# A change to a kernel

A Trainium2 kernel in raw Bass. Each change is traced through the code before it is run; then its result is given, and at the end why.

## The inputs

From the reference program:

~~~python
D_MODEL = 1024
BATCH = 1
SEQ = 512
DEPTH = 2
N_META = 16
BLOCK_Q = 128
MIX_WIDTH = D_MODEL // 2
V_HEAD_DIM = 64
MLA_HEADS = MIX_WIDTH // V_HEAD_DIM
QK_NOPE_DIM = 64
QK_ROPE_DIM = 32
QK_HEAD_DIM = QK_NOPE_DIM + QK_ROPE_DIM
Q_LORA_RANK = 3 * D_MODEL // 8
KV_LORA_RANK = D_MODEL // 4
ROPE_BASE = 10000.0
CONV_WIDTH = MIX_WIDTH
CONV_K = 3
S5_WIDTH = MIX_WIDTH
S5_GROUP = 16
S5_GROUPS = S5_WIDTH // S5_GROUP
S5_STATE = 64
N_BRANCH = 3
D_FF = 128 * ((8 * D_MODEL // 3 + 127) // 128)
ALPHA = (2.0 * DEPTH) ** 0.25
BETA = (8.0 * DEPTH) ** -0.25
LN_EPS = 1e-5
RMS_EPS = 1e-6
IN_SPLITS = (Q_LORA_RANK, KV_LORA_RANK, QK_ROPE_DIM, CONV_WIDTH, CONV_WIDTH, CONV_WIDTH, S5_WIDTH, N_BRANCH * D_MODEL)
D_IN = sum(IN_SPLITS)
kernel_name = "hybrid_mla_shortconv_s5_deepnorm_macaron"
~~~

The reference program's inputs, by name, type and shape:

~~~text
x: float32 [1, 512, 1024]
meta: float32 [16, 1024]
ffn1_w_gate: float32 [2, 1024, 2816]
ffn1_w_up: float32 [2, 1024, 2816]
ffn1_w_down: float32 [2, 2816, 1024]
ln1_g: float32 [2, 1024]
ln1_b: float32 [2, 1024]
w_in: float32 [2, 1024, 5792]
mla_q_norm_g: float32 [2, 384]
mla_w_uq: float32 [2, 384, 768]
mla_kv_norm_g: float32 [2, 256]
mla_w_ukv: float32 [2, 256, 1024]
mla_w_o: float32 [2, 512, 1024]
conv_w: float32 [2, 3, 512]
conv_b: float32 [2, 512]
conv_w_out: float32 [2, 512, 1024]
s5_a_re: float32 [2, 32, 64]
s5_a_im: float32 [2, 32, 64]
s5_log_dt: float32 [2, 32]
s5_b_re: float32 [2, 32, 64, 16]
s5_b_im: float32 [2, 32, 64, 16]
s5_c_re: float32 [2, 32, 16, 64]
s5_c_im: float32 [2, 32, 16, 64]
s5_d: float32 [2, 32, 16]
s5_w_glu: float32 [2, 512, 512]
s5_b_glu: float32 [2, 512]
s5_w_out: float32 [2, 512, 1024]
w_o: float32 [2, 1024, 1024]
ln2_g: float32 [2, 1024]
ln2_b: float32 [2, 1024]
ffn2_w_gate: float32 [2, 1024, 2816]
ffn2_w_up: float32 [2, 1024, 2816]
ffn2_w_down: float32 [2, 2816, 1024]
ln3_g: float32 [2, 1024]
ln3_b: float32 [2, 1024]
~~~

## The kernel

This version passes the check below. Parts that the changes do not touch are left out, as marked.

~~~python
import numpy as np
import concourse.bass as bass
from concourse import mybir
from contextlib import ExitStack
P = 128
D_MODEL, SEQ, DEPTH, N_META = 1024, 512, 2, 16
L = SEQ + N_META
HALF = L // 2
TB = 3
TOK = HALF // TB
SUM_AT = 272
MIX = D_MODEL // 2
HEADS, NOPE, ROPE, VDIM = 8, 64, 32, 64
QKD = NOPE + ROPE
QR, KVR = 3 * D_MODEL // 8, D_MODEL // 4
CONV_K = 3
GROUP, GROUPS, STATE = 16, 32, 64
D_FF = P * ((8 * D_MODEL // 3 + P - 1) // P)
ALPHA = (2.0 * DEPTH) ** 0.25
LN_EPS, RMS_EPS = 1e-5, 1e-6
KD, NF, MT = D_MODEL // P, D_FF // P, MIX // P
TC = 8
# ... lines 23 to 30 stand in the diff
C_KR = QR + KVR
C_XBAR = C_KR + ROPE
C_B = C_XBAR + MIX
C_C = C_B + MIX
C_U = C_C + MIX
C_G = C_U + MIX
KR_AT = 64
SLOTS = 4
RAW = 2
STATES_AT = 8
AHEAD = SLOTS - 1
PARTS = [(0, 6), (6, 8), (14, 8)]
PART_AT = [sum(2 * nf + KD for _, nf in PARTS[:n]) for n in range(len(PARTS))]
FFN_CH = 2 * NF + len(PARTS) * KD
WHOLE = KD // 2
FFN_TAKES = (len(PARTS) - 1) * KD + WHOLE
TAKES = 2 * FFN_TAKES + WHOLE
HALF_BANK = [(0, 2, 1, 3), (0, 2, 0, 2)]
V_BANK = [6, 7, 4, 5, 0]
WARM = 30
B_FFN1 = 0
B_M1 = B_FFN1 + FFN_CH
N_M1 = 10
B_CONV = B_M1 + N_M1
B_V = B_CONV + 3 * MT
B_GLU = B_V + 2
B_HEAD = B_GLU + MT
B_MERGE = B_HEAD + 4 * HEADS
B_WO = B_MERGE + 4 * KD
B_FFN2 = B_WO + KD
CH = B_FFN2 + FFN_CH
assert CH % SLOTS == 0 and not (B_M1 | B_HEAD | B_MERGE | B_WO | B_FFN2) % SLOTS
# ... lines 63 to 71 left out
PC_QG, PC_KG = 48, 51
# ... lines 73 to 102 left out
def build(nc, t):
    f32, f32r = mybir.dt.float32, mybir.dt.float32r
    ALU, ACT, AX = mybir.AluOpType, mybir.ActivationFunctionType, mybir.AxisListType
    ds = bass.ds
    ctx = ExitStack()
    with ctx:
        UNIT = L * 4
        base = (nc.sbuf_base + 31) // 32 * 32
        ctx.enter_context(nc.sbuf_tensor("arena", [P, ARENA_WORDS], f32))
# ... lines 112 to 129 left out
        U = lambda k: m0 + k * UNIT
        stat, stat_off = new("stat", [P, 5, L])
        ident, _ = new("ident", [P, P])
# ... lines 133 to 147 left out
        small, _ = new("softmax_cols", [P, 4, 2 * NQ])
        assert top[0] <= base + ARENA_WORDS * 4, top[0]
        end = lambda words: U(52) - 4 * words
        cl_at = end(TC * 2 * 512)
# ... lines 152 to 157 left out
        lfS = at("s5_in_states", [P, 2, PAIRS, GROUP, TC], f32, end(2 * PAIRS * GROUP * TC))
# ... lines 159 to 162 left out
        X = at("s5_state", [P, 2, PAIRS, NC], f32, U(4))
# ... lines 164 to 169 left out
        kvl = at("ckv_lo", [P, 2 * L + P], f32r, U(19))
        kvf = at("ckv_raw", [P, 2, L], f32, U(19))
        kvo = U(19) + (2 * L + P) * 4
        decays = at("s5_decays", [P, PAIRS, NC], f32, kvo)
        kvh = at("ckv_hi", [P, 2 * L + P], f32r, kvo)
        cqh = at("cq_hi", [P, 3, L], f32r, U(24))
        back = at("s5_back", [P, 4, HALF], f32, U(10))
        K = at("s5_toeplitz", [P, MT, TC, P], f32, lfT_at)
        yh = at("s5_y_hi", [P, MT, L], f32r, U(41))
        yl = at("s5_y_lo", [P, MT, L], f32r, U(45))
        mh = at("mix_hi", [P, KD, L], f32r, U(36))
        ml = at("mix_lo", [P, KD, L], f32r, U(0))
        mlf = at("mix_rest", [P, KD, L], f32, U(0))
        sh = at("s5_hi", [P, MT, L], f32r, U(8))
        oh = at("att_hi", [P, MT, L], f32r, U(12))
        sl = at("s5_lo", [P, MT, L], f32r, U(28))
        slf = at("s5_rest", [P, MT, L], f32, U(28))
        ol = at("att_lo", [P, MT, L], f32r, U(32))
        olf = at("att_rest", [P, MT, L], f32, U(32))
        V = at("v", [P, NQ, HEADS * VDIM], f32, U(36))
        PT = at("probs_T", [P, NQ, L], f32, U(41))
        pr = at("probs", [P, 2, L], f32, U(46))
        qT = at("q", [P, 2, L], f32, U(48))
        kT = at("k", [P, 2, L], f32, U(50))
        vb = at("v_head", [P, 2, NQ, VDIM], f32, stat_off + 3 * UNIT)
        conv_u = at("conv_u", [P, L + 2], f32, stat_off + UNIT)
        s5p = at("s5_params", [P, 12, PAIRS], f32, stat_off)
        tmp = at("s5_tmp", [P, 4, 512], f32, stat_off)
        ghf, yhf, ohf, shf, mhf = (v.bitcast(f32) for v in (gh, yh, oh, sh, mh))
        kvh3, kvl3 = (v[:, 0:2 * L].rearrange("p (k t) -> p k t", k=2) for v in (kvh, kvl))
        ps = ctx.enter_context(nc.psum_tensor("ps", [P, 8, 512], f32))
# ... lines 201 to 206 stand in the diff
        w_rounded, w_split, chunk_done = sem("w_rounded"), sem("w_split"), sem("chunk_done")
        const_in, out_written = sem("const_in"), sem("out_written")
        x_ready = [sem("x_ready_a"), sem("x_ready_b")]
        z_half = [sem("z_half_a"), sem("z_half_b")]
        half_done, ln_dev, ln_root = sem("half_done"), sem("ln_dev"), sem("ln_root")
        ln_out = [sem("ln_out_a"), sem("ln_out_b")]
        pair_in = [sem(f"pair_in{k}") for k in range(KD // 2)]
        rest_in = [sem(f"rest_in{k}") for k in range(2)]
        par_in, s5p_in, b_in, c_in = sem("par_in"), sem("s5p_in"), sem("b_in"), sem("c_in")
        dve_step, passed = sem("dve_step"), sem("passed")
        silu_done, hid_done = sem("silu_done"), sem("hid_done")
        z_taken, ln_sums, ln_stat = sem("z_taken"), sem("ln_sums"), sem("ln_stat")
        ln_square = sem("ln_square")
        ln_mean, ln_var, ln_scaled, ln_hi = sem("ln_mean"), sem("ln_var"), sem("ln_scaled"), sem("ln_hi")
        ln_wide = sem("ln_wide")
        dt_done, trig_in, trig_done, s5_half = sem("dt_done"), sem("trig_in"), sem("trig_done"), sem("s5_half")
        m1_taken, lf_ready, lf_turned, lf_taken, cl_ready, f_ready = (
            sem("m1_taken"), sem("lf_ready"), sem("lf_turned"), sem("lf_taken"), sem("cl_ready"), sem("f_ready"))
        kr_taken = sem("kr_taken")
        u_stacked, rms_taken = sem("u_stacked"), sem("rms_taken")
        f_taken, scan_done, conv_taken, conv_hi, conv_done = (sem("f_taken"), sem("scan_done"), sem("conv_taken"),
                                                              sem("conv_hi_done"), sem("conv_done"))
        rms_sums, rms_stat, rms_sd, rms_scaled, rms_hi, lat_ready = (
            sem("rms_sums"), sem("rms_stat"), sem("rms_sd"), sem("rms_scaled"), sem("rms_hi"),
            sem("lat_ready"))
        k_zero, k_ready, k_taken, y_ready, y_taken, gelu_done, yh_done, y_split = (
            sem("k_zero"), sem("k_ready"), sem("k_taken"), sem("y_ready"), sem("y_taken"), sem("gelu_done"),
            sem("yh_done"), sem("y_split"))
        glu_sig, glu_out = sem("glu_sig"), sem("glu_out")
        kr_done, kr_set, v_done, v_taken = sem("kr_done"), sem("kr_set"), sem("v_done"), sem("v_taken")
        q_copied, k_copied, q_turned, q_ready, vb_done = (sem("q_copied"), sem("k_copied"), sem("q_turned"),
                                                          sem("q_ready"), sem("vb_done"))
        w_swapped, conv_sig, conv_mul = sem("w_swapped"), sem("conv_sig"), sem("conv_mul")
        s_split, o_split = sem("s_split"), sem("o_split")
        s_done, nb_ready, p_exp, p_ready, t_done, pt_done, pv_done, o_done = (
            sem("s_done"), sem("nb_ready"), sem("p_exp"), sem("p_ready"), sem("t_done"), sem("pt_done"),
# ... lines 243 to 250 left out
        def loop(eng, start, end):
            eng.sem_inc(passed, 1)
            return eng.Fori(start, end)
# ... lines 254 to 258 left out
        def _(sp):
            def load(l, c, it_chunks, ncols, src, k):
                wait_apart(sp, w_split, l * CH + it_chunks + (c + 1))
                dst = w_raw[:, c % RAW, 0:ncols].rearrange("p (k m) -> p k m", k=k)
                sp.dma_start(dst, src).then_inc(w_loaded[c % RAW], 16)
            def rows(w, l, r0, nk, c0, nm):
                return w[ds(l, 1), r0:r0 + nk * P, ds(c0, nm)].rearrange("a (k p) m -> p (a k) m", p=P)
            def load_q(l, c, it_chunks, h):
                wait_apart(sp, w_split, l * CH + it_chunks + (c + 1))
                dst = w_raw[:, c % RAW, 0:3 * P].rearrange("p (k m) -> p k m", k=3)
                uq, rot = t["mla_w_uq"], ROPE // 2
                sp.dma_start(dst[:, :, 0:QKD], rows(uq, l, 0, 3, h * QKD, QKD)).then_inc(w_loaded[c % RAW], 16)
                for n in range(2):
                    sp.dma_start(dst[:, :, QKD + n * rot:QKD + (n + 1) * rot],
                                 rows(uq, l, 0, 3, h * QKD + (NOPE + (1 - n) * rot), rot)).then_inc(w_swapped, 16)
            def load_kr(l, c):
                wait_apart(sp, w_split, l * CH + (c + 1))
                dst = w_raw[:, c % RAW, 0:8 * P].rearrange("p (k m) -> p k m", k=KD)
                w_in, rot, at_ = t["w_in"], ROPE // 2, KR_AT + ROPE
                sp.dma_start(dst[:, :, 0:at_], rows(w_in, l, 0, KD, C_KR - KR_AT, at_)).then_inc(w_loaded[c % RAW], 16)
                for n in range(2):
                    sp.dma_start(dst[:, :, at_ + n * rot:at_ + (n + 1) * rot],
# ... lines 281 to 291 left out
            with sp.Fori(0, DEPTH) as l:
# ... lines 293 to 301 left out
                for k in range(2):
                    src = w_v[ds(l, 1), k * P:(k + 1) * P, :, 1, :].rearrange("a p h d -> (a p) h d")
                    load(l, B_V + k, 0, HEADS * VDIM, src, HEADS)
# ... lines 305 to 326 left out
            for h, t0 in enumerate((N_META, HALF)):
                t1 = (h + 1) * HALF
# ... lines 329 to 378 left out
        def _(pe):
            pe.sem_inc(chunk_done, SLOTS)
            pe.sem_inc(t_done, 2)
# ... lines 382 to 385 left out
            def product(out, c, k0, hi, lo, n_tiles, first, last, m=P, at=0, split=None, halves=(0, 1), behind_first=None):
                s = c % SLOTS
                for n, (w, x) in enumerate(((w_hi, hi), (w_hi, lo), (w_lo, hi))):
# ... lines 389 to 392 left out
                    for k in range(n_tiles):
                        cols = slice((at + k) * m, (at + k + 1) * m)
                        for h in halves:
                            ins = nc.tensor.matmul(out[0:m, h], w[:, s, cols], x[:, k0 + k, HALVES[h]],
                                                   start=first and k == 0 and n == 0,
                                                   stop=last and k == n_tiles - 1 and n == 2)
                return ins
            def by_tiles(l, outs, c, hi, lo, ready, n0, nk=KD, halves=(0, 1), free=(), at_tile=None, then=None):
                for k in range(nk):
                    if k == at_tile:
                        then()
                    for j, out in enumerate(outs):
# ... lines 405 to 410 left out
                        for n, (w, x) in enumerate(((w_hi, hi), (w_hi, lo), (w_lo, hi))):
                            if k == 0 and n == 2:
                                split_ready(l, c + j)
                            for h in halves:
                                ins = nc.tensor.matmul(out[:, h], w[:, (c + j) % SLOTS, k * P:(k + 1) * P],
                                                       x[:, k, HALVES[h]],
                                                       start=k == 0 and n == 0, stop=k == nk - 1 and n == 2)
                        if k == nk - 1 and 1 in halves:
# ... lines 419 to 432 left out
            def sum_over_features(src, out, start=True, stop=True):
                for h in range(2):
                    ins = nc.tensor.matmul(out[:, h], ones[:], src[:, h * HALF:(h + 1) * HALF], start=start, stop=stop)
# ... lines 436 to 440 left out
            def layer_norm_sums(n, h):
                pe.wait_ge(ln_sums, n * 3 + (h + 3))
                for src, bank in ((stat[:, 1], 4 + h), (stat[:, 2], 6 + h)):
                    for j in range(TB):
                        t0 = h * HALF + j * TOK
                        ins = nc.tensor.matmul(ps[0:TOK, bank, SUM_AT + j:SUM_AT + j + 1], src[:, t0:t0 + TOK],
                                               ones[:, 0:1], start=True, stop=True)
                    ins.then_inc(ln_stat, 1)
            def spread(h, src, bank):
                for j in range(TB):
                    ins = nc.tensor.matmul(ps[:, bank, j * TOK:(j + 1) * TOK],
                                           src[0:TOK, h, j:j + 1].to_broadcast([TOK, P]), ident[0:TOK, 0:TOK],
# ... lines 453 to 461 left out
            def last_tiles(l, which, c, hi, lo, nk):
                n = l * 3 + which
                t0 = takes_at(l, which, (len(PARTS) - 1) * (which != 1))
                for h in range(2):
                    for d in range(WHOLE, KD):
# ... lines 467 to 471 left out
                        bank = HALF_BANK[h][d - WHOLE]
                        s = (c + d) % SLOTS
                        for p, (w, x) in enumerate(((w_hi, hi), (w_hi, lo), (w_lo, hi))):
# ... lines 475 to 478 left out
                            for k in range(nk):
                                ins = nc.tensor.matmul(ps[:, bank, 0:HALF], w[:, s, k * P:(k + 1) * P],
                                                       x[:, k, HALVES[h]], start=p == 0 and k == 0,
                                                       stop=p == 2 and k == nk - 1)
# ... lines 483 to 536 left out
            def turn_inputs(l, n):
# ... lines 538 to 542 left out
                for k in range(4):
                    ins = nc.tensor.transpose(ps[:, 4 + n % 4, k * P:(k + 1) * P],
                                              lfS[:, n % 2, 4 * (n // 2) + k].rearrange("p h s -> p (h s)"),
                                              ident[:])
# ... lines 547 to 559 left out
            def s5_states_in(l):
                pe.wait_ge(u_stacked, l * 128 + 128)
                pe.wait_ge(lf_taken, l * 8 + 8)
                for m in range(MT):
                    pe.wait_ge(m1_taken, l * (N_M1 - 1) + (STATES_AT + m + 1))
                    for ri in range(2):
                        for q in range(4):
                            for g in range(2):
                                p = 4 * m + q
                                ins = nc.tensor.matmul(ps[64 * g:64 * g + 64, 2 * m + ri, q * NC:(q + 1) * NC],
# ... lines 570 to 594 left out
            def s5_toeplitz(l):
                pe.wait_ge(cl_ready, l + 1)
                for m in range(MT):
                    for q in range(4):
                        p = 4 * m + q
                        for ri in range(2):
                            ins = nc.tensor.matmul(ps[32 * q:32 * q + 32, 2 + m, 0:TC * 32],
# ... lines 602 to 605 left out
            def s5_outputs(l):
# ... lines 607 to 609 left out
                for m in range(MT):
# ... lines 611 to 613 left out
                    for j in range(TC):
                        for bank, (lo, up) in enumerate(((0, 4), (4, 8))):
# ... lines 616 to 618 left out
                            nc.tensor.matmul(ps[:, a + bank, (s0 - lo) * NC:4 * NC], K[:, m, j, :],
                                             ug[:, s0 - j:up - j, m, :], start=j == 0, stop=False,
                                             skip_group_check=True)
                    for s in range(TC):
                        for ri in range(2):
                            for q in range(4):
                                p = 4 * m + q
                                ins = nc.tensor.matmul(
                                    ps[32 * q:32 * q + 32, a + s // 4, (s % 4) * NC:(s % 4 + 1) * NC],
                                    cl[:, s, ri, p * 32:(p + 1) * 32], X[:, ri, p, :],
                                    start=False, stop=ri == 1, skip_group_check=True)
                    ins.then_inc(y_ready, 1)
            def glu(l):
                by_tiles(l, [pair(MT - 1 - m) for m in range(MT)], B_GLU, yh, yl, y_split, l * MT, nk=MT,
                         free=[(v_taken, l * NQ + 2), (v_taken, l * NQ + 4), None, (v_taken, l * NQ + NQ)])
            def values(l):
# ... lines 635 to 637 left out
                for k in range(2):
# ... lines 639 to 641 left out
                    for i in range(NQ):
                        tok = slice(k * L + i * P, k * L + (i + 1) * P)
                        for n, (x, w) in enumerate(((kvh, w_hi), (kvl, w_hi), (kvh, w_lo))):
                            ins = nc.tensor.matmul(ps[:, V_BANK[i], :], x[:, tok], w[:, s, 0:HEADS * VDIM],
                                                   start=k == 0 and n == 0, stop=k == 1 and n == 2)
                        if k == 1:
                            ins.then_inc(v_done, 1)
                    if k == 0:
                        ins.then_inc(chunk_done, 1)
                pe.wait_ge(v_done, l * NQ + NQ)
                pe.sem_inc(chunk_done, 1)
            def heads(l):
                def make_q(i, b):
                    c = B_HEAD + 4 * b
                    split_ready(l, c, i * 8)
                    pe.wait_ge(conv_sig, l * HEADS + i * 2 + b)
                    product(pair(3 - b), c, 0, cqh, cql, 3, True, True).then_inc(chunk_done, 1)
                def make_k(i, b):
                    c = B_HEAD + 4 * b + 1
                    split_ready(l, c, i * 8)
                    pe.wait_ge(conv_mul, l * HEADS + i * 2 + b)
                    product(pair(2 + b), c, 0, kvh3, kvl3, 2, True, True).then_inc(chunk_done, 1)
                def gate(i, b, part):
                    c = B_HEAD + 4 * b + 2
                    if part == 0:
                        split_ready(l, c, i * 8)
                    return product(pair(2 + b), c, 4 * part, xh, xl, 4, part == 0, part == 1, at=4 * part)
                def branch(i, b, part):
                    c = B_HEAD + 4 * b + 3
                    if part == 0:
                        split_ready(l, c, i * 8)
                        pe.wait_ge(o_done, l * HEADS + i * 2 + b)
                    return product(pair(3 - b), c, 2 * part, zh, zl, 2, part == 0, part == 1, at=2 * part)
                def scores(h0, b, j):
                    q0, nq = QT[j]
                    if j == 0:
# ... lines 678 to 685 stand in the diff
                                                   kT[0:QKD, b, h * HALF:(h + 1) * HALF], start=True, stop=True)
                    ins.then_inc(s_done, 1)
                def transposes(h0, b, j):
                    q0, nq = QT[j]
# ... lines 690 to 705 stand in the diff
                    if last:
                        pe.wait_ge(conv_sig, h0 + (b + 1))
                    else:
                        pe.wait_ge(q_copied, h0 + (b + 2))
# ... lines 710 to 722 stand in the diff
                                start=k == 0, stop=stop, skip_group_check=True)
                            if stop:
                                ins.then_inc(pv_done, 1)
                def head(i, b, i_next, last=False):
                    h0, n0, n = l * HEADS + i * 2, l * HEADS + i_next * 2, 1 - b
                    gate(i, b, 0)
                    transposes(h0, b, 0)
                    scores(h0, b, 2)
                    transposes(h0, b, 1)
                    scores(h0, b, 3)
                    gate(i, b, 1).then_inc(chunk_done, 1)
                    transposes(h0, b, 2)
                    branch(i, b, 0)
                    transposes(h0, b, 3)
                    scores(h0, b, 4)
                    branch(i, b, 1).then_inc(chunk_done, 1)
                    if last:
                        values_ready(h0, b, 3, last)
                        values_sum(h0, b, (0,))
                        transposes(h0, b, 4)
                        values_ready(h0, b, NQ, last)
                        values_sum(h0, b, (1,))
                        return
                    make_q(i_next, n)
                    transposes(h0, b, 4)
                    make_k(i_next, n)
                    values_ready(h0, b, NQ, last)
                    values_sum(h0, b)
                    scores(n0, n, 0)
                    scores(n0, n, 1)
                pe.wait_ge(glu_sig, l * MT + 1)
                make_q(0, 0)
                pe.wait_ge(glu_sig, l * MT + 2)
                make_k(0, 0)
                pe.wait_ge(glu_sig, l * MT + MT)
                pe.wait_ge(kr_set, l + 1)
                scores(l * HEADS, 0, 0)
                scores(l * HEADS, 0, 1)
                with loop(pe, 0, HEADS // 2 - 1) as i:
                    head(i, 0, i)
                    head(i, 1, i + 1)
                head(HEADS // 2 - 1, 0, HEADS // 2 - 1)
                head(HEADS // 2 - 1, 1, 0, last=True)
            def merge(l):
                with loop(pe, 0, KD // 2) as i:
                    for b in range(2):
                        for r, (yhi, ylo) in enumerate(((sh, sl), (oh, ol))):
                            n = 2 * b + r
                            c = B_MERGE + 2 * n
                            rounded(l, c, i * 8)
                            pe.wait_ge(gate_sig, l * 2 * KD + i * 4 + (n + 1))
                            if n == 1:
# ... lines 775 to 793 left out
            for n in range(WARM):
                nc.tensor.matmul(ps[:, 7, 0:P], ones[:], ones[:], start=True, stop=True)
# ... lines 796 to 810 left out
        def _(act):
            def ACTV(out, in_, f=ACT.Copy, **kw):
                return nc.scalar.activation(out, in_, f, **kw)
            def round_ahead(l, c, per4=0, i=None, times=1):
# ... lines 815 to 823 left out
                ACTV(w_hi[:, c % SLOTS, 0:n], w_raw[:, c % RAW, 0:n]).then_inc(w_rounded, 1)
            def square(l, which, k, h=None):
# ... lines 826 to 832 left out
                if k == 0:
                    ins = ACTV(pair(3), two(z[:, k]), ACT.Square)
                else:
                    ins = ACTV(stat[:, 3 + k % 2, cols], z[:, k, cols], ACT.Square)
                ins.then_inc(ln_square, 1)
            def norm_tile(l, which, k, h):
# ... lines 839 to 841 left out
                if h == 0:
                    ACTV(xh[:, k, HALVES[0]], ps[:, 1 + 2 * (k % 2), 0:HALF], ACT.Identity,
                         bias=par[:, col:col + 1]).then_inc(ln_hi, 1)
                    return
                ACTV(z[:, k, HALVES[1]], z[:, k, HALVES[1]], ACT.Identity, bias=par[:, col:col + 1]).then_inc(ln_out[1], 1)
                act.wait_ge(ln_out[1], n * KD + (k + 1))
                ACTV(xh[:, k, HALVES[1]], z[:, k, HALVES[1]]).then_inc(ln_hi, 1)
            def norm_out(l, which, k):
                col = PC_LN + which * 16 + 8 + k
                if which == 2:
                    act.wait_ge(x_ready[0], (l * 3 + which + 1) * KD + (k + 1))
                    ACTV(z[:, k, HALVES[0]], ps[:, 1 + 2 * (k % 2), 0:HALF], ACT.Identity,
# ... lines 854 to 875 left out
            def ffn(l, b0, w):
                def gate(part, i, j, ahead=True):
# ... lines 878 to 881 left out
                    if isinstance(i, int):
                        act.wait_ge(chunk_done, done_at(l, c + 4 * i))
                        dst = glf[:, 2 * i + j]
                    else:
                        act.wait_ge(chunk_done, done_at(l, c) + i * 4)
                        dst = glf[:, ds(i * 2 + j, 1)].rearrange("p a t -> p (a t)")
                    ACTV(two(dst), pair(2 * j), ACT.Silu).then_inc(silu_done, 1)
                    round_ahead(l, c + 1, 1, i, nf // 2)
                gate(0, 0, 0, ahead=False)
                if w == 0:
                    act.wait_ge(s5p_in, l * 16 + 16)
                    ACTV(s5p[:, 2], s5p[:, 2], ACT.Exp).then_inc(dt_done, 1)
                gate(0, 0, 1)
                if w == 0:
                    act.wait_ge(trig_in, l + 1)
                    ACTV(s5p[:, 3], s5p[:, 3], ACT.Exp)
                    ACTV(s5p[:, 6], s5p[:, 4], ACT.Sin)
                    ACTV(s5p[:, 7], s5p[:, 4], ACT.Sin, scale=0.5).then_inc(trig_done, 1)
# ... lines 900 to 915 left out
            def take_turned(l, n):
                act.wait_ge(lf_turned, l * 8 + (n + 1))
                ACTV(lfT[:, n % 2, 4 * (n // 2):4 * (n // 2) + 4],
                     ps[:, 4 + n % 4, :].rearrange("p (q n) -> p q n", q=4)).then_inc(lf_taken, 1)
            def take_toeplitz(l):
                wait_apart(act, k_zero, l + 1)
                for m in range(MT):
                    act.wait_ge(k_ready, l * MT + (m + 1))
                    for q in range(4):
                        r = slice(32 * q, 32 * q + 32)
                        ACTV(K[r, m, :, r], ps[r, 2 + m, 0:TC * 32].rearrange("p (j o) -> p j o", j=TC)).then_inc(k_taken, 1)
# ... lines 927 to 929 left out
            act.sem_inc(pt_done, 2)
# ... lines 931 to 937 left out
            ACTV(tok_tmp[:, 0, 0:1], ones[:, 0:1], ACT.Silu).then_inc(table_set, 1)
            for c in range(2):
                round_ahead(0, c - AHEAD)
            for dst, name in ((ident[:], "c_ident"), (mask[:], "c_mask"), (rope_cos[64:96, :], "c_cos"),
                              (rope_sin[64:96, :], "c_sin"), (rope_sin[96:128, :], "c_sin")):
                act.dma_start(dst, t[name]).then_inc(const_in, 16)
            for c in range(2, SLOTS):
                round_ahead(0, c - AHEAD)
            with act.Fori(0, DEPTH) as l:
# ... lines 947 to 950 left out
                for dst, name, done in ((bS[:], "s5_b", b_in), (bcomp[:], "s5_b_own", b_in), (cl[:, 0], "s5_c", c_in)):
                    act.dma_start(dst, t[name][ds(l, 1)].rearrange("a p k c -> (a p) k c")).then_inc(done, 16)
                ffn(l, B_FFN1, 0)
                for n in range(N_M1):
# ... lines 955 to 968 left out
                    src = pair(n % 4)
                    if n < MT:
                        for h in range(2):
                            out = ug[:, :, n, h * HC:(h + 1) * HC]
                            ins = ACTV(out, src[:, h].rearrange("p (c s) -> p s c", s=TC))
                        ins.then_inc(m1_taken, 1)
                    elif n < MT + 3:
                        ACTV(two(cqf[:, n - MT]), src).then_inc(m1_taken, 1)
                    else:
                        ACTV(two(kvf[:, n - MT - 3]), src).then_inc(m1_taken, 1)
                act.wait_ge(rms_taken, l + 1)
                ACTV(stat[:, 3:5], stat[:, 3:5], ACT.Sqrt).then_inc(rms_sd, 1)
# ... lines 981 to 984 left out
                for m in range(MT):
                    act.wait_ge(y_taken, l * MT + (m + 1))
                    ACTV(ug[:, :, m], ug[:, :, m], ACT.Gelu_apprx_tanh).then_inc(gelu_done, 1)
                act.wait_ge(kr_done, l + 1)
                for b in range(2):
                    ins = ACTV(kT[64:96, b], kr[64:96])
                ins.then_inc(kr_set, 1)
                for k in range(2):
                    round_ahead(l, B_V + k)
                for k in range(NQ):
                    act.wait_ge(v_done, l * NQ + (k + 1))
                    ACTV(V[:, k], ps[:, V_BANK[k], :]).then_inc(v_taken, 1)
                for m in range(MT):
                    if m == MT - AHEAD:
                        act.wait_ge(w_swapped, l * SWAPPED + 64)
                    if m < MT - 1:
                        round_ahead(l, B_GLU + m)
                    act.wait_ge(chunk_done, done_at(l, B_GLU + m))
                    ACTV(two(stat[:, m]), pair(MT - 1 - m), ACT.Sigmoid,
                         bias=par[:, PC_GB + m:PC_GB + m + 1]).then_inc(glu_sig, 1)
                def take_q(i, b):
                    c = B_HEAD + 4 * b
                    act.wait_ge(chunk_done, done_at(l, c) + i * 8)
                    ACTV(two(qT[0:NOPE, b]), pair(3 - b)[0:NOPE]).then_inc(q_copied, 1)
                def take_k(i, b):
                    c = B_HEAD + 4 * b + 1
                    act.wait_ge(chunk_done, done_at(l, c) + i * 8)
                    ACTV(two(kT[0:NOPE, b]), pair(2 + b)[0:NOPE]).then_inc(k_copied, 1)
                def take_v(i, b):
                    ACTV(vb[:, b], V[:, :, ds((i * 2 + b) * VDIM, VDIM)]).then_inc(vb_done, 1)
                def take_gate(i, b):
                    act.wait_ge(chunk_done, done_at(l, B_HEAD + 4 * b + 2) + i * 8)
                    act.wait_ge(conv_mul, l * HEADS + i * 2 + b)
                    ACTV(two(stat[:, 0]), pair(2 + b), ACT.Tanh, scale=0.5).then_inc(conv_sig, 1)
                def exps(i, b, j):
                    n, buf = (l * HEADS + i * 2 + b) * NQ + (j + 1), (NQ * b + j) % 2
                    q0, nq = QT[j]
# ... lines 1022 to 1042 stand in the diff
                        first, end = PV_AT[part:part + 2]
                        ins = ACTV(olf[64 * b:64 * b + 64, ds(i, 1), first:end].rearrange("p a t -> p (a t)"),
                                   ps[64 * part:64 * part + 64, 4 + 2 * b + part, 0:end - first])
                    ins.then_inc(o_done, 1)
                def head(i, b, i_next, swapped=None):
                    exps(i, b, 0)
                    exps(i, b, 1)
                    c = B_HEAD + 4 * b + 2
                    round_ahead(l, c, 2, i)
                    copy_t(i, b, 0)
                    exps(i, b, 2)
                    copy_t(i, b, 1)
                    exps(i, b, 3)
                    take_gate(i, b)
                    round_ahead(l, c + 1, 2, i)
                    copy_t(i, b, 2)
                    copy_t(i, b, 3)
                    exps(i, b, 4)
                    if i_next is not None:
                        take_q(i_next, 1 - b)
                    copy_t(i, b, 4)
                    if i_next is not None:
                        take_k(i_next, 1 - b)
                        take_v(i_next, 1 - b)
                        round_ahead(l, B_HEAD + 4 * (1 - b), 2, i_next)
                        if swapped is not None:
                            act.wait_ge(w_swapped, swapped)
                        round_ahead(l, B_HEAD + 4 * (1 - b) + 1, 2, i_next)
                    take_o(i, b)
                take_q(0, 0)
                take_k(0, 0)
                round_ahead(l, B_GLU + MT - 1)
# ... lines 1075 to 1078 left out
                wait_apart(act, v_taken, l * NQ + NQ)
# ... lines 1080 to 1085 left out
                with act.Fori(0, KD // 2) as i:
                    for n in range(4):
# ... lines 1088 to 1091 left out
                        ACTV(two(stat[:, n % 2]), pair(2 * (n % 2)), ACT.Tanh, scale=0.5).then_inc(gate_sig, 1)
# ... lines 1093 to 1096 left out
        def _(dve):
# ... lines 1098 to 1105 left out
            def layer_norm(l, which, st, scale, bd):
                n = l * 3 + which
                t0 = takes_at(l, which, (len(PARTS) - 1) * (which != 1))
                def take(k):
                    dve.wait_ge(chunk_done, done_at(l, bd + k))
                    ins = stt(two(z[:, k]), pair(k % 2), scale, two(z[:, k]), MUL, ADD)
                    follow(ins, z_taken, t0 + (k + 3))
                def add_tile(k):
                    st.done(tt(pair(2), pair(2), two(z[:, k]), ADD))
                def add_square(k, square):
                    dve.wait_ge(ln_square, n * 12 + square)
                    st.done(tt(pair(3), pair(3), two(stat[:, 3 + k % 2]), ADD))
                def take_half(k, h):
# ... lines 1119 to 1123 left out
                    ins = stt(z[:, k, cols], ps[:, HALF_BANK[h][k - WHOLE], 0:HALF], scale, z[:, k, cols], MUL, ADD)
                    follow(ins, z_half[h], n * 4 + (k - 3) + 4 * h)
                    total = ps[:, 4 + h, 0:HALF]
                    st.done(tt(total if k < KD - 1 else stat[:, 1, cols], total, z[:, k, cols], ADD))
                def add_half_square(k, h, square):
                    cols, total = HALVES[h], ps[:, 6 + h, 0:HALF]
# ... lines 1130 to 1136 left out
                for k in range(KD):
                    ins = tt(two(z[:, k]), two(z[:, k]), pair(3), SUB)
# ... lines 1139 to 1141 left out
                st.done(ts(pair(2), two(z[:, 0]), 1.0, None, MUL))
# ... lines 1143 to 1156 left out
                def tail(h):
                    cols = HALVES[h]
                    mean, root = ps[:, 4 + h, 0:HALF], ps[:, 6 + h, 0:HALF]
                    scaled = lambda k: z[:, k, cols] if h else ps[:, 1 + 2 * (k % 2), 0:HALF]
                    sums, squares = (ps[0:TOK, b + h, SUM_AT:SUM_AT + TB] for b in (4, 6))
# ... lines 1162 to 1202 left out
            def ffn(l, b0, w, st):
                for part, ((f0, nf), at_) in enumerate(zip(PARTS, PART_AT)):
                    bu, bd = b0 + at_, b0 + at_ + 2 * nf
                    t0 = takes_at(l, 2 * w, part)
                    for f in range(nf):
# ... lines 1208 to 1210 left out
                        st.done(tt(two(glf[:, f]), two(glf[:, f]), pair(2 * (f % 2) + 1), MUL))
# ... lines 1212 to 1222 left out
                    for d in range(KD):
                        dve.wait_ge(chunk_done, done_at(l, bd + d))
                        ins = stt(two(z[:, d]), pair(d % 2), 0.5 / ALPHA, two(z[:, d]), MUL, ADD)
# ... lines 1226 to 1335 left out
            def out_step(l, j, st):
# ... lines 1337 to 1344 left out
                for dst, a, b in zip(p4, (lr, li, lr, li), (br, bi, bi, br)):
                    ins = tt(by_pair(dst), a, b, MUL)
# ... lines 1347 to 1351 left out
            def conv_tile(l, m, st):
# ... lines 1353 to 1358 left out
                taken(ts(two(stat[:, 0]), there(0), 1.0, None, MUL), 0)
                taken(tt(two(conv_u[:, 2:]), two(stat[:, 0]), there(1), MUL), 1)
# ... lines 1361 to 1364 left out
                taken(tt(two(zlf[:, m]), two(stat[:, 0]), there(2), MUL), 2)
                split_tile(st, zh[:, m], zl[:, m], zlf[:, m]).then_inc(conv_done, 1)
            def scan_begin(l, st):
# ... lines 1368 to 1370 left out
                st.done(dve.memset(X[:, :, :, 0:1].rearrange("p r q c -> p (r q) c"), 0.0))
                N = NC - 1
                t2 = [stat[:, n, 0:4 * N].rearrange("p (q c) -> p q c", q=4) for n in range(2)]
                for m in range(MT):
                    dve.wait_ge(f_ready, l * MT + (m + 1))
                    fr, fi = (ps[:, 2 * m + n, 0:4 * NC].rearrange("p (q c) -> p q c", q=4)[:, :, 0:N] for n in range(2))
                    wr, wi = (v[:, 4 * m:4 * m + 4, 1:NC] for v in turns)
                    gr, gi = (X[:, n, 4 * m:4 * m + 4, 1:NC] for n in range(2))
# ... lines 1379 to 1385 left out
            def scan(l, st):
                for n in range(2):
                    y = X[:, n].rearrange("p q c -> p (q c)")
                    ins = nc.vector.tensor_tensor_scan(y, decays[:].rearrange("p q c -> p (q c)"), y, 0.0, MUL, ADD)
                st.done(ins)
            def scan_turned_back(l, m, st):
                a, b, c, d = (back[:, n] for n in range(4))
                wr, wi = (v[:, 4 * m:4 * m + 4].rearrange("p q c -> p (q c)") for v in turns)
                yr, yi = (X[:, n, 4 * m:4 * m + 4].rearrange("p q c -> p (q c)") for n in range(2))
# ... lines 1395 to 1405 left out
            def latent_sums(l, st):
                for n, (src, k1, m0_) in enumerate(((cqf, 3, MT), (kvf, 2, MT + 3))):
                    for k in range(k1):
                        dve.wait_ge(m1_taken, l * (N_M1 - 1) + (m0_ + k + 5))
                        dst = stat[:, 3 + n] if k == 0 else stat[:, 0]
                        ins = tt(dst, src[:, k], src[:, k], MUL)
# ... lines 1412 to 1418 left out
                src = pair((N_M1 - 1) % 4)
                tt(two(kr[64:96]), src[64:96], two(rope_cos[64:96]), MUL)
                follow(tt(two(stat[64:96, 2]), src[96:128], two(rope_sin[96:128]), MUL), kr_taken, l + 1)
                tt(kr[64:96], kr[64:96], stat[64:96, 2], ADD).then_inc(kr_done, 1)
            def latent_stats(l):
                dve.wait_ge(rms_stat, l * 2 + 2)
                for n, width in enumerate((QR, KVR)):
                    ins = ts(two(stat[:, 3 + n]), pair(2 + n), 1.0 / width, RMS_EPS, MUL, ADD)
# ... lines 1427 to 1434 left out
            def latent_tiles(l, n, st):
                src, hi, lo, k1, col = ((cqf, cqh, cql, 3, PC_QG), (kvf, kvh3, kvl3, 2, PC_KG))[n]
                for k in range(k1):
                    g = par[:, col + k:col + k + 1]
                    st.done(tt(src[:, k], src[:, k], stat[:, 3 + n], MUL))
                    st.done(ts(hi[:, k], src[:, k], g, None, MUL))
                    stt(lo[:, k], src[:, k], g, hi[:, k].bitcast(f32), MUL, SUB).then_inc(lat_ready, 1)
            def s5_outputs(l, st):
                for m in range(MT):
                    dve.wait_ge(y_ready, l * MT + (m + 1))
                    half = lambda ap: ap.rearrange("p (h s) c -> p h s c", h=2)
                    stt(half(ug[:, :, m]), half(ug[:, :, m]), par[:, PC_D + m:PC_D + m + 1],
                        ps[:, 2 * (m % 2):2 * (m % 2) + 2, 0:HALF].rearrange("p h (s c) -> p h s c", s=TC // 2),
                        MUL, ADD).then_inc(y_taken, 1)
                tok = lambda ap: ap.rearrange("p (c s) -> p c s", s=TC)
                for m in range(MT):
                    dve.wait_ge(gelu_done, l * MT + (m + 1))
                    gelu = ug[:, :, m].rearrange("p s c -> p c s")
                    st.done(ts(tok(yh[:, m]), gelu, 1.0, None, MUL))
                    tt(tok(yl[:, m]), gelu, tok(yhf[:, m]), SUB).then_inc(y_split, 1)
                for m in range(MT):
                    dve.wait_ge(glu_sig, l * MT + (m + 1))
                    gelu = ug[:, :, m].rearrange("p s c -> p c s")
                    tt(tok(slf[:, m]), gelu, tok(stat[:, m]), MUL).then_inc(glu_out, 1)
            def heads(l, st):
                scale = QKD ** -0.5
                at_head = lambda i, b: l * HEADS + i * 2 + b
                def rope_q(i, b):
                    dve.wait_ge(chunk_done, done_at(l, B_HEAD + 4 * b) + i * 8)
                    src = pair(3 - b)
                    tt(two(qT[64:96, b]), src[64:96], two(rope_cos[64:96]), MUL)
                    follow(tt(two(stat[64:96, 1 + b]), src[96:128], two(rope_sin[96:128]), MUL),
                           q_turned, at_head(i, b) + 1)
                    tt(qT[64:96, b], qT[64:96, b], stat[64:96, 1 + b], ADD).then_inc(q_ready, 1)
                def row_max(i, b, j):
# ... lines 1470 to 1479 stand in the diff
                       MUL).then_inc(nb_ready, 1)
                def normalise(i, b, j):
                    q0, nq = QT[j]
                    col, buf = NQ * b + j, (NQ * b + j) % 2
                    dve.wait_ge(p_exp, at_head(i, b) * NQ + (j + 1))
                    st.done(nc.vector.reciprocal(small[0:nq, 3, col:col + 1], small[0:nq, 2, col:col + 1]))
                    n = q0 + nq
                    ts(pr[0:nq, buf, 0:n], pr[0:nq, buf, 0:n], small[0:nq, 3, col:col + 1], None,
                       MUL).then_inc(p_ready, 1)
                def take_branch(i, b):
                    dve.wait_ge(conv_sig, at_head(i, b) + 1)
                    dve.wait_ge(chunk_done, done_at(l, B_HEAD + 4 * b + 3) + i * 8)
                    dst = mlf[:, ds(i * 2 + b, 1)].rearrange("p a (h t) -> p (a h) t", h=2)
                    stt(dst, two(stat[:, 0]), 1.0, pair(3 - b), ADD, MUL).then_inc(conv_mul, 1)
                def head(i, b, i_next, last=False):
                    row_max(i, b, 0)
                    row_max(i, b, 1)
                    normalise(i, b, 0)
                    normalise(i, b, 1)
                    row_max(i, b, 2)
                    row_max(i, b, 3)
                    normalise(i, b, 2)
                    normalise(i, b, 3)
                    row_max(i, b, 4)
                    take_branch(i, b)
                    normalise(i, b, 4)
# ... lines 1506 to 1511 stand in the diff
                    head(i, 0, i)
                    head(i, 1, i + 1)
                    st.leave(HEADS // 2 - 1)
                head(HEADS // 2 - 1, 0, HEADS // 2 - 1)
                head(HEADS // 2 - 1, 1, 0, last=True)
            def split_branches(l, st):
                for m in range(MT):
                    st.done(ts(sh[:, m], slf[:, m], 1.0, None, MUL))
                    tt(sl[:, m], slf[:, m], shf[:, m], SUB).then_inc(s_split, 1)
                dve.wait_ge(o_done, l * HEADS + HEADS)
                for m in range(MT):
                    st.done(ts(oh[:, m], olf[:, m], 1.0, None, MUL))
                    tt(ol[:, m], olf[:, m], ohf[:, m], SUB).then_inc(o_split, 1)
            def merge(l, st):
                with loop(dve, 0, KD // 2) as i:
                    st.enter(i, 6)
                    for b in range(2):
                        k = ds(i * 2 + b, 1)
                        flat = lambda ap: ap[:, k].rearrange("p a t -> p (a t)")
                        for r in range(2):
                            n = 2 * b + r
                            dve.wait_ge(gate_sig, l * 2 * KD + i * 4 + (n + 3))
                            dve.wait_ge(chunk_done, done_at(l, B_MERGE + 2 * n + 1) + i * 8)
                            ins = stt(two(stat[:, 2]), two(stat[:, n % 2]), 1.0, pair(2 * (n % 2) + 1), ADD, MUL)
                            follow(ins, merge_mul, l * 2 * KD + i * 4 + (n + 3))
                            st.done(tt(flat(mlf), flat(mlf), stat[:, 2], ADD))
                        tt(flat(z), flat(xhf), flat(xlf), ADD)
                        st.done(ts(flat(mh), flat(mlf), 1.0, None, MUL))
                        tt(flat(ml), flat(mlf), flat(mhf), SUB).then_inc(mix_done, 1)
                    st.leave(KD // 2)
            dve.sem_inc(hid_done, 2)
# ... lines 1543 to 1638 left out
~~~

## The check

Each version is built for the chip and then run in the instruction-level simulator with its race detector on. The run must end, and the outputs must be finite and agree with the reference within bounds. A version can fail by a data race, a semaphore race, a deadlock, NaN or inf, wrong values, a read of memory that it has not written, or a refusal by the build. The simulator fills memory that was never written with NaN and refuses most reads of bytes that still belong to an earlier tile. The race detector takes semaphore waits and drains, with what follows from them, as order. Queue order serves between TensorE's matmuls and transposes, except in the row-tile case below; on another engine it does not order a compute instruction's write after an earlier compute instruction's read, whatever the distance. It also counts as data races, when nothing orders them, two engines on one PSUM bank and 32-partition quadrant, reads included; two matmuls from different row tiles of one tiling mode into one bank and quadrant; and two Pool instructions in which different Q7 cores both read or both write the same 16 partitions, the cores being counted from each operand's start partition. A wait on an engine's compute instruction covers its earlier compute instructions. Most reads of SBUF or PSUM bytes last written under another tensor's name are refused, padding included.

## Change 1, to the kernel above

~~~diff
--- before.py
+++ after.py
@@ -23,8 +23,11 @@
 NC = L // TC
 HC = NC // 2
 PAIRS = GROUPS // 2
-QT = [(i * P, min(P, L - i * P)) for i in range((L + P - 1) // P)]
-NQ = len(QT)
+KT = [(i * P, min(P, L - i * P)) for i in range((L + P - 1) // P)]
+NQ = len(KT)
+EDGE = KT[-1][1]
+QT = [(0, EDGE)] + [(EDGE + i * P, P) for i in range(NQ - 1)]
+EDGE_AT = 400
 VREG = (NQ - 1) * P
 PV_AT = [0, 352, L]
 C_CKV = QR
@@ -201,6 +204,10 @@
         pair = lambda k: ps[:, 2 * k:2 * k + 2, 0:HALF]
         two = lambda ap: ap.rearrange("p (h t) -> p h t", h=2)
         HALVES = [slice(0, HALF), slice(HALF, L)]
+        def edge(b, j):
+            if j == NQ - 1:
+                return ps[0:EDGE, 1, EDGE_AT:EDGE_AT + EDGE]
+            return ps[0:EDGE, 2 + (NQ * b + j) % 2, j * P:j * P + EDGE]
         def sem(name):
             return ctx.enter_context(nc.semaphore(name))
         w_loaded = [sem(f"w_loaded{s}") for s in range(RAW)]
@@ -678,8 +685,8 @@
                         pe.wait_ge(q_ready, h0 + (b + 1))
                         pe.wait_ge(k_copied, h0 + (b + 1))
                     if j < NQ - 1:
-                        ins = nc.tensor.matmul(ps[:, j % 2, 0:q0 + P], qT[0:QKD, b, q0:q0 + nq],
-                                               kT[0:QKD, b, 0:q0 + P], start=True, stop=True)
+                        ins = nc.tensor.matmul(ps[0:nq, j % 2, 0:q0 + nq], qT[0:QKD, b, q0:q0 + nq],
+                                               kT[0:QKD, b, 0:q0 + nq], start=True, stop=True)
                     else:
                         for h in range(2):
                             ins = nc.tensor.matmul(ps[0:nq, h, 0:HALF], qT[0:QKD, b, q0:q0 + nq],
@@ -690,16 +697,10 @@
                     buf = (NQ * b + j) % 2
                     wait_apart(pe, p_ready, (h0 + b) * NQ + (j + 1))
                     wait_apart(pe, pt_done, (h0 + b) * NQ + (j + 1))
-                    for k in range(j + 1):
-                        k0, nk = QT[k]
-                        if nk == P:
-                            ins = nc.tensor.transpose(ps[:, 2 + buf, k * nq:(k + 1) * nq],
-                                                      pr[0:nq, buf, k0:k0 + P], ident[0:nq, 0:nq])
-                        else:
-                            ins = nc.tensor.matmul(ps[0:nk, 2 + buf, k * nq:(k + 1) * nq],
-                                                   pr[0:nq, buf, k0:k0 + nk], ident[0:nq, 0:nq],
-                                                   start=True, stop=True)
-                    ins.then_inc(t_done, 1)
+                    for k in range(j):
+                        nc.tensor.transpose(ps[:, 2 + buf, k * P:(k + 1) * P], pr[:, buf, k * P:(k + 1) * P], ident[:])
+                    nc.tensor.matmul(edge(b, j), pr[0:nq, buf, j * P:j * P + EDGE], ident[0:nq, nq - EDGE:nq],
+                                     start=True, stop=True).then_inc(t_done, 1)
                 def values_ready(h0, b, tiles, last):
                     wait_apart(pe, pt_done, (h0 + b) * NQ + (tiles + 2))
                     wait_apart(pe, vb_done, h0 + (b + 1))
@@ -710,13 +711,13 @@
                         pe.wait_ge(q_turned, h0 + (b + 2))
                 def values_sum(h0, b, parts=(0, 1)):
                     for k in range(NQ):
-                        k0, nk = QT[k]
+                        k0, nk = KT[k]
                         for part in parts:
                             first, end = PV_AT[part:part + 2]
                             q0 = max(k0, first)
                             if q0 >= end:
                                 continue
-                            stop = k == NQ - 1 or QT[k + 1][0] >= end
+                            stop = k == NQ - 1 or KT[k + 1][0] >= end
                             ins = nc.tensor.matmul(
                                 ps[64 * part:64 * part + 64, 4 + 2 * b + part, q0 - first:end - first],
                                 vb[0:nk, b, k, :], PT[0:nk, k, q0:end],
@@ -1022,21 +1023,17 @@
                     act.wait_ge(nb_ready, n)
                     act.wait_ge(t_done, n)
                     col = NQ * b + j
-                    src, dst = (ps[:, j % 2, 0:q0 + P], pr[:, buf, 0:q0 + P]) if nq == P else (
-                        pair(0)[0:nq], two(pr[0:nq, buf]))
+                    src, dst = (ps[0:nq, j % 2, 0:q0 + nq], pr[0:nq, buf, 0:q0 + nq]) if j < NQ - 1 else (
+                        pair(0), two(pr[:, buf]))
                     ACTV(dst, src, ACT.Exp, scale=QKD ** -0.5, bias=small[0:nq, 1, col:col + 1],
                          accum_out=small[0:nq, 2, col:col + 1]).then_inc(p_exp, 1)
                 def copy_t(i, b, j):
                     n, bank = (l * HEADS + i * 2 + b) * NQ + (j + 3), 2 + (NQ * b + j) % 2
                     q0, nq = QT[j]
                     act.wait_ge(t_done, n)
-                    if nq == P:
-                        ins = ACTV(PT[:, 0:j + 1, q0:q0 + P],
-                                   ps[:, bank, 0:(j + 1) * P].rearrange("p (k q) -> p k q", q=P))
-                    else:
-                        ACTV(PT[:, 0:j, q0:q0 + nq], ps[:, bank, 0:j * nq].rearrange("p (k q) -> p k q", q=nq))
-                        ins = ACTV(PT[0:nq, j, q0:q0 + nq], ps[0:nq, bank, j * nq:(j + 1) * nq])
-                    ins.then_inc(pt_done, 1)
+                    if j:
+                        ACTV(PT[:, 0:j, q0:q0 + P], ps[:, bank, 0:j * P].rearrange("p (k q) -> p k q", q=P))
+                    ACTV(PT[0:EDGE, j, j * P:j * P + EDGE], edge(b, j)).then_inc(pt_done, 1)
                 def take_o(i, b):
                     wait_apart(act, pv_done, 2 * (l * HEADS) + i * 4 + 2 * (b + 1))
                     for part in range(2):
@@ -1470,10 +1467,10 @@
                     q0, nq = QT[j]
                     col = NQ * b + j
                     dve.wait_ge(s_done, at_head(i, b) * NQ + (j + 1))
-                    if nq == P:
-                        diag, row, ax = ps[:, j % 2, q0:q0 + P], ps[:, j % 2, 0:q0 + P], AX.X
+                    if j < NQ - 1:
+                        diag, row, ax = ps[0:nq, j % 2, q0:q0 + nq], ps[0:nq, j % 2, 0:q0 + nq], AX.X
                     else:
-                        diag, row, ax = ps[0:nq, 1, q0 - HALF:L - HALF], pair(0)[0:nq], AX.XY
+                        diag, row, ax = ps[:, 1, q0 - HALF:L - HALF], pair(0), AX.XY
                     st.done(tt(diag, diag, mask[0:nq, 0:nq], ADD))
                     st.done(nc.vector.tensor_reduce(small[0:nq, 0, col:col + 1], row, ax, ALU.max))
                     ts(small[0:nq, 1, col:col + 1], small[0:nq, 0, col:col + 1], -scale, None,
@@ -1506,6 +1503,8 @@
                     if not last:
                         rope_q(i_next, 1 - b)
                 dve.wait_ge(glu_out, l * MT + MT)
+                for k in range(NQ - 1):
+                    dve.memset(PT[:, k, k * P:k * P + EDGE], 0.0)
                 rope_q(0, 0)
                 with loop(dve, 0, HEADS // 2 - 1) as i:
                     st.enter(i, 30)
~~~

### Trace

1. The hunks, in order.
 - Constants: `KT` takes the old tiling. `QT` becomes (0,16), (16,128), (144,128), (272,128), (400,128). `EDGE`=16, `EDGE_AT`=400.
 - `edge(b, j)`: PSUM bank 2+buf at column j*128, or bank 1 at 400:416 for j=4.
 - `scores`: output `ps[0:nq, j % 2, 0:q0 + nq]`.
 - `transposes`: j full transposes and one 16x16 matmul into `edge`, which increments `t_done`.
 - `values_sum`: key tiles from `KT`.
 - `exps`, `copy_t`: new shapes; `copy_t` writes `PT`, increments `pt_done`.
 - `row_max`: the tail case becomes full height.
 - DVE `heads`: four memsets on `PT[:, k, k*P:k*P+16]`.

2. Shapes of scores, with L=528, HALF=264, NQ=5. j=0 writes bank 0, 16 rows, columns 0:16. j=1 writes bank 1, 0:144. j=2 writes bank 0, 0:272. j=3 writes bank 1, 0:400. j=4 writes both banks, 264 columns each. The diagonal for j=4 is bank 1, 400-264=136 to 264, which is keys 400:528. Each diagonal block is square with the same offset between query and key, and the same mask served every 128-tile before, so `mask[0:nq, 0:nq]` fits. The shapes close.

3. Does the edge matmul pick the right block? With `lhsT.T @ rhs`, out[m, n] = pr[nq-16+n, j*128+m]. The last 16 queries of tile j are j*128 to j*128+15, and the keys are the same range. `PT[0:16, j, j*128:j*128+16]` receives keys by queries. For j=0, nq=16 and the identity slice is 0:16. Correct. Earlier queries of the tile have zero probability on these keys, so nothing is lost.

4. Is all of `PT` that `values_sum` reads written? For key tile k, queries start at k*128. Columns k*128 to +16 come from the memset plus rows 0:16 from the edge copy; columns from 16+k*128 come from copies j>k, each covering `PT[:, 0:j, q0:q0 + P]`. Tile 4 reads 16 rows, columns 512:528, written by the edge of j=4. Complete, under the name `PT`.

5. Do the memsets race? `PT` lies at U(41) to U(46), over `yh` and part of `yl`. PE reads those in `glu`; `glu_sig` follows `chunk_done` for each glu chunk, and DVE does `dve.wait_ge(glu_out, l * MT + MT)` before the memsets, after waiting on every `glu_sig`. That wait also covers DVE's own reads of `yhf`. ACT's first overwrite, `copy_t(0)`, waits `t_done`, which follows `p_ready` from a later DVE instruction. Ordered on both sides. A memset in SBUF is a legal DVE operation.

6. Is the bank 1 edge of j=4 safe? PE writes it after `wait_apart(pe, p_ready, ...)` for j=4, so row_max and exp of bank 1 are over. ACT reads it in `copy_t(4)`. The next PE write to bank 1 is `scores(n0, n, 1)`, after `values_ready(h0, b, NQ, last)`, which waits `pt_done` for all five copies. `make_q` and `make_k` use pairs 2 and 3, banks 4 to 7. DVE's next row_max on bank 1 follows that scores. Per the Trainium skill's PSUM page, a `first_mm` matmul clears bits and not data, so the start=True edge matmuls beside transposed data in banks 2 and 3 destroy nothing.

7. Bank 2+buf reuse: `transposes` waits `pt_done` at (h0+b)*5+j+1. With `act.sem_inc(pt_done, 2)` at the start, this means copies up to j-2 of this head, which held the same bank. The edge copy is the last of the copy's two instructions and carries the increment, so the earlier one is covered. For j<4 the edge ends at 3*128+16=400, inside the 512-column bank. Closed.

8. `pr`: exp writes `0:q0 + nq` = 0 to j*128+16, and the transposes read 0 to j*128 on all 128 partitions for j>=1. Covered. `t_done` in `exps` still frees the buffer two tiles back. DVE's step count of 30 per trip is 2 heads x 5 x (2+1), unchanged; the memsets stand outside the loop.

9. Does anything still depend on the old query tiling by a literal? The unchanged last head runs:
 `values_ready(h0, b, 3, last)` then `values_sum(h0, b, (0,))`, then `transposes(h0, b, 4)`.
 `values_ready` waits `pt_done >= (h0 + b) * NQ + (tiles + 2)`. With tiles=3 that is 5h+5, which is the initial 2 plus 5h plus three copies: j=0, 1, 2 of this head.
 Part 0 is `PV_AT` 0 to 352. Under the old `QT`, three copies covered queries 0:384, enough. Under the new `QT`, j=0..2 cover 0:16, 16:144, 144:272. Queries 272:352 are written by `copy_t(3)`, `PT[:, 0:3, 272:400]`, so the wait is one copy short.

10. Does another wait order `copy_t(3)` before this read? PE between `transposes(3)` and `values_sum` does `scores(h0, b, 4)`, `branch(i, b, 1)` and `values_ready`. `transposes(3)` itself waits `pt_done` at 5h+4, two copies. `values_ready` adds `vb_done` and, in the last case, `conv_sig` at h0+b+1. On ACT `take_gate` (conv_sig) and `round_ahead(l, c + 1, ...)` for the branch weights both stand before `copy_t(i, b, 2)`. `scores` waits for q and k only at j=0 in the printed lines. The first PE wait that reaches past `copy_t(3)` comes in `transposes(4)`, through `p_ready` of j=4 or `pt_done` of 5h+5 again, after the read.

11. In the other direction, `copy_t(3)` waits `t_done` at 5h+6, which is the edge matmul of j=3, issued before `values_sum`. So it does not wait for the PE read either. The PE read of `PT[0:nk, k, q0:352]` for k=0, 1, 2 and ACT's write of columns 272:400 on the same bytes have no order in either direction. The other heads call `values_ready(h0, b, NQ, last)` and are unaffected.

12. Weighing: shapes, edge placement, memsets and operand legality close. The step 9 overlap is unordered on every schedule in each layer's last head, so the detector should report it. If the PE read came first it would also use the earlier head's probabilities, but the race would be met first. The forecast is a data race on `PT` between PE's part 0 sum and ACT's `copy_t(3)`.

Verdict before the run: it fails with a data race (chance of passing: 4 in 100).

### Result

The version failed with a data race.

~~~text
RaceCondition: Single-core race (core 0)
WRITE(probs_T_110) without proper synchronization with prior op READ(probs_T_110) which is PE instruction #5890, but this WRITE is only synchronized with PE instructions through #5875.
Prior Instruction I-6928 :  PE Matmult wait:S[conv_sig]>=R[PE_tmp_4781] out=[dt.float32@ps_set+3072:[[4096, 64], [1, 352]]] in=[dt.float32@probs_T_110_set:[[2640, 128], [1, 352]], dt.float32@v_head_114_set+320:[[640, 128], [1, 64]]] start_tensor_calc=True stop_tensor_calc=False tile_size=(128, 64) tile_position=(0, 0) 
Current Instruction I-11222 : ACT Activation wait:S[t_done]>=R[Activation_tmp_11219] out=[dt.float32@probs_T_110_set+272:[[2640, 128], [528, 3], [1, 128]]] in=[dt.float32@ps_set+1024:[[4096, 128], [1, 384]], 0, 1, 0] func=ActivationFunctionType.Copy 
~~~

## Trying a fix

Step 9 found this fault. The Activation write at +272, three tiles of 128 columns, is `copy_t(3)`; the Matmult reading columns 0 to 352 is part 0's k=0 product. `values_ready(h0, b, 3, last)` must count four copies, so its tile argument becomes 4.

~~~diff
--- before.py
+++ after.py
@@ -739,5 +739,5 @@
                     branch(i, b, 1).then_inc(chunk_done, 1)
                     if last:
-                        values_ready(h0, b, 3, last)
+                        values_ready(h0, b, 4, last)
                         values_sum(h0, b, (0,))
                         transposes(h0, b, 4)
~~~

The wait becomes 5h+6, reached by `copy_t(3)`, so its write precedes part 0's reads. No cycle forms: that copy needs only the edge matmul of `transposes(h0, b, 3)`, issued earlier. `copy_t(4)` writes columns from 400 upward, outside part 0. The last head's bank 1 edge is freed by the later wait for all five copies. The remaining risk is a fault in the second layer or in left-out lines that the first stop hid. Chance of passing: 88 in 100.

The patched version passed the check.

The run confirms the wait's new count in the simulator; the patched version was not run on a chip. It cures the fault and gives up only the part 0 sum's start ahead of `copy_t(3)`. The forecast's "that copy needs only the edge matmul" is too narrow: on ACT it also stands behind `exps(i, b, 3)`, `take_gate` and `copy_t(i, b, 2)`, all fed by earlier PE work, and behind `round_ahead(l, c + 1, 2, i)`, whose waits are in left-out lines. For that call, the forecast that no cycle forms rests on the passing run. The other printed calls wait for `NQ` tiles.

## Why change 1 failed

The deciding rule is in the code: the count must cover every column that the reader takes. Before the change, `copy_t(3)` wrote queries 384:512, apart from part 0's columns, so three copies were enough. The Trainium skill's architecture page says that engines run in parallel and order only through semaphores, so a chip could read the earlier head's probabilities in 272:352. That harm was not run.

The trace in hindsight. The trace's forecast was right, and by the real cause. Step 9 decided it, with step 11 showing no order in the other direction.

Step 10 is false in part: "through `p_ready` of j=4 or `pt_done` of 5h+5 again". 5h+5 counts three copies, j=0 to 2, so it does not reach `copy_t(3)`; `p_ready` of j=4 does, because `exps(i, b, 4)` follows `copy_t(i, b, 3)` on ACT.

Step 10 also calls `round_ahead(l, c + 1, ...)` the one for "the branch weights". The preload `round_ahead(0, c - AHEAD)` indicates that it likely rounds a chunk three further on; its left-out lines decide that.

The patched version's pass settles, for the check, the edge placement, memsets and bank 1 edge of steps 3 to 6.

To carry over. When a change shifts the boundaries of tiles, recount every literal number of tiles in a wait against the columns that its reader takes, including special paths such as the last head.
